# A change to a kernel

A Trainium2 kernel in Tile. Each change is traced through the code before it is run; then its result is given, and at the end why.

## The inputs

From the reference program:

~~~python
D_MODEL = 1024
BATCH = 1
SEQ = 256
DEPTH = 1
EPS = 1e-6
CONV_WIDTH = 4
N_BRANCHES = 3
GMLP_WIDTH = D_MODEL
GMLP_GROUPS = 8
GMLP_GROUP_DIM = GMLP_WIDTH // GMLP_GROUPS
GMLP_CHUNK = 128
LRU_WIDTH = D_MODEL
LRU_HEADS = 8
LRU_HEAD_DIM = LRU_WIDTH // LRU_HEADS
LRU_C = 8.0
SSD_WIDTH = D_MODEL
SSD_HEAD_DIM = 64
SSD_HEADS = SSD_WIDTH // SSD_HEAD_DIM
SSD_GROUPS = 4
SSD_HEADS_PER_GROUP = SSD_HEADS // SSD_GROUPS
SSD_STATE = 128
SSD_CHUNK = 128
SSD_CONV_DIM = SSD_WIDTH + 2 * SSD_GROUPS * SSD_STATE
MLP_HIDDEN = 4 * D_MODEL
GMLP_IN = 2 * GMLP_WIDTH
LRU_IN = 2 * LRU_WIDTH
SSD_IN = SSD_WIDTH + SSD_CONV_DIM + SSD_HEADS
GATE_IN = N_BRANCHES * D_MODEL
D_IN = GMLP_IN + LRU_IN + SSD_IN + GATE_IN
SPLIT_POINTS = (GMLP_IN,
                GMLP_IN + LRU_IN,
                GMLP_IN + LRU_IN + SSD_WIDTH,
                GMLP_IN + LRU_IN + SSD_WIDTH + SSD_CONV_DIM,
                GMLP_IN + LRU_IN + SSD_IN)
HEAD_DIM = 64
ATT_HEADS = 8
D_FF = 2816
def setup_inputs(seed=0):
    out = dict(first_inputs(seed))
    for name, value in second_inputs(seed + 1).items():
        if name != "x":
            out[name + "_2"] = value
    return out
def setup_inputs(seed=0):
    import zlib
    import numpy as np
    out = dict(_drawn_inputs(seed))
    spreads = {}
    factors = {'lru_b_r': 8.0,
     'lru_b_i': 6.653,
     'rwkv_w2_2': 2.798,
     'rwkv_k_k_2': 2.768,
     'rwkv_lnx_w_2': 3.679,
     'rwkv_lnx_b_2': 22.2,
     'ffn2_post_g_2': 3.543,
     'attn_out_g_2': 2.824,
     'rwkv_r_k_2': 2.892}
    for name, (base, spread) in spreads.items():
        noise = np.random.default_rng([zlib.crc32(name.encode()), seed]).standard_normal(out[name].shape)
        drawn = base * np.exp(spread * noise) if base else spread * noise
        out[name] = __import__('jax').numpy.asarray(drawn.astype(out[name].dtype))
    for name, factor in factors.items():
        out[name] = (out[name] * factor).astype(out[name].dtype)
    return out
~~~

## The kernel

This version passes the check below. Parts that the changes do not touch are left out, as marked.

~~~python
import numpy as np
from contextlib import ExitStack
import concourse.bass as bass
import concourse.tile as tile
from concourse import mybir
from concourse.masks import make_identity
from concourse._compat import with_exitstack
F = mybir.dt.float32
R = mybir.dt.float32r
I32 = mybir.dt.int32
AF = mybir.ActivationFunctionType
OP = mybir.AluOpType
# ... lines 13 to 19 stand in the diff
        self.nc = nc = tc.nc
        pool = lambda name, bufs: ctx.enter_context(tc.tile_pool(name=name, bufs=bufs))
        self.wrawp = pool("wraw", wraw)
        self.wspp = pool("wsp", wsp)
        self.cp = pool("cp", 1)
        self.bp = pool("bp", slots)
        self.sp = pool("sp", 1)
        self.dp = ctx.enter_context(tc.tile_pool(name="dp", bufs=1, space=bass.MemoryType.DRAM))
        self.ps = ctx.enter_context(tc.tile_pool(name="ps", bufs=4, space=bass.MemoryType.PSUM))
        self.n = 0
        self.chunks, self.loaded, self.taken, self.ahead, self.loading = [], [], 0, 1, iter(())
        self.ident = self.const([P, P], "ident")
        make_identity(nc, self.ident)
        self.neghalf = self.const([P, 8], "neghalf")
        nc.gpsimd.memset(self.neghalf, -0.5)
    def const(self, shape, name, dtype=F):
        return self.cp.tile(shape, dtype, name=name)
    def psum(self, name="b", tag="b"):
        self.n += 1
        return self.ps.tile([P, 512], F, tag=tag, name=f"{name}_{self.n}")
    def m4(self, shape, name, dtype=F):
        self.n += 1
        return self.bp.tile(shape, dtype, tag="m4", name=f"{name}_{self.n}")
    def m2(self, shape, name, dtype=F):
        self.n += 1
        return self.sp.tile(shape, dtype, tag="m2", name=f"{name}_{self.n}", bufs=8)
    def m1(self, shape, name, dtype=F):
        self.n += 1
        return self.sp.tile(shape, dtype, tag="m1", name=f"{name}_{self.n}", bufs=7)
    def sm(self, shape, name, dtype=F):
        self.n += 1
        return self.sp.tile(shape, dtype, tag="sm", name=f"{name}_{self.n}", bufs=16)
    def fpair(self, name, dtype=F):
        return [self.m4([P, 4, S], f"{name}{i}", dtype) for i in range(2)]
    def fhl(self, name):
        return self.fpair(name + "h", R), self.fpair(name + "l", R)
    def plan(self, chunks):
        self.chunks += chunks
    def take(self, *spec):
        if self.taken == len(self.chunks):
            self.chunks.append(spec)
        want = self.chunks[self.taken]
        assert want[0].tensor.name == spec[0].tensor.name and want[1:5] == spec[1:5], (want, spec)
        self.taken += 1
        while len(self.loaded) < min(self.taken + self.ahead, len(self.chunks)):
            self.load()
        self.finish()
        out, self.loaded[self.taken - 1] = self.loaded[self.taken - 1], None
        return out
    def load(self):
        self.finish()
        out = []
        self.loading = self.wstream(out, *self.chunks[len(self.loaded)])
        self.loaded.append(out)
        next(self.loading)
    def step(self):
        next(self.loading, None)
# ... lines 77 to 83 stand in the diff
        raw = self.wrawp.tile([P, kt, ncol], F, tag="raw", name=f"raw_{n}")
# ... lines 85 to 97 stand in the diff
        nc = self.nc
        wh, wl = w
        xh, xl = x
        for k in range(8):
            a = wh[:, k, :m]
            bh, bl = xh[k // 4][:, k % 4, :], xl[k // 4][:, k % 4, :]
            nc.tensor.matmul(out, a, bh, start=k == 0, stop=False)
            nc.tensor.matmul(out, a, bl, start=False, stop=False)
            nc.tensor.matmul(out, wl[:, k, :m], bh, start=False, stop=k == 7)
    def mm_t(self, out, ah, al, w, k, c0, n, start, stop):
        nc = self.nc
        wh, wl = w
        nc.tensor.matmul(out, ah, wh[:, k, c0:c0 + n], start=start, stop=False)
        nc.tensor.matmul(out, ah, wl[:, k, c0:c0 + n], start=False, stop=False)
        nc.tensor.matmul(out, al, wh[:, k, c0:c0 + n], start=False, stop=stop)
    def split(self, hi, lo, src, eng=None):
        nc = self.nc
        nc.scalar.activation(hi, src, AF.Copy)
# ... lines 116 to 122 stand in the diff
        for j in range(width // P):
            ps = self.psum("pf")[:, :S]
            self.mm_f(ps, units[j], x)
            yield j, ps
    def proj_f(self, w, c0, x, then, width=256):
        units = self.take(w, 0, 8, c0, width)
        ps = self.psum("pf")
        for j in range(width // P):
            self.mm_f(ps[:, j * S:(j + 1) * S], units[j], x)
        then(ps)
    def units_t(self, w, c0, x, out):
        xh, xl = x
        out += [self.psum("pt", "a") for _ in range(2)]
        for i in range(2):
            units = self.take(w, i * 512, 4, c0, 512)
            for u in range(2):
                for tok in range(2):
                    ts = slice(tok * P, (tok + 1) * P)
                    for k in (2 * u, 2 * u + 1):
                        self.mm_t(out[tok], xh[i][:, k, ts], xl[i][:, k, ts], units[u], k % 2, 0, 512,
                                  i == 0 and k == 0, i == 1 and k == 3)
                yield
    def proj_t(self, w, c0, x, then):
        ps = []
        for _ in self.units_t(w, c0, x, ps):
            pass
        for tok in range(2):
            then(ps[tok], tok)
    def junk(self, n):
        self.n += 1
        return self.sp.tile([P, n], mybir.dt.bfloat16, tag="m2", name=f"junk_{self.n}", bufs=8)
# ... lines 154 to 159 left out
    def sumsq(self, src, n=D):
        ss = self.sm([P, 1], "ss")
        self.nc.scalar.activation(self.junk(n), src, AF.Square, accum_out=ss)
        return ss
    def turned(self, src, q):
        tp = self.psum("tp")
        for i in range(4):
            self.nc.tensor.transpose(tp[:, i * P:(i + 1) * P], src[:, (q * 4 + i) * P:(q * 4 + i + 1) * P], self.ident)
        return tp
    def turned_split(self, tp, x, tok, q):
        ts = slice(tok * P, (tok + 1) * P)
        self.split(x[0][q][:, :, ts], x[1][q][:, :, ts], tp.rearrange("p (k t) -> p k t", t=P))
    def transposed(self, src, x, tok):
        for q in range(2):
            self.turned_split(self.turned(src, q), x, tok, q)
    def rstd2(self, ss):
        s = self.sm([P, 1], "s1")
        self.nc.vector.tensor_tensor(s, ss[:, 0:1], ss[:, 1:2], op=OP.add)
        return self.rstd_of(s, D, 1e-6)
    def squares(self, src):
        ss = self.sm([P, 2], "ss")
        for c in range(2):
            self.nc.scalar.activation(self.junk(512), src[c], AF.Square, accum_out=ss[:, c:c + 1])
            yield ss
    def scaled_x(self, h, r, gain, x, tok):
        xn = self.m4([P, D], "xn")
        tps = []
        for q in range(2):
            qs = slice(q * 512, (q + 1) * 512)
            self.nc.vector.scalar_tensor_tensor(xn[:, qs], h[:, qs], r, gain[:, qs], op0=OP.mult, op1=OP.mult)
            tps.append(self.turned(xn, q))
# ... lines 191 to 194 left out
    def norm_x(self, h, gain, x, tok):
        for ss in self.squares([h[:, :512], h[:, 512:]]):
            yield
        r = self.rstd2(ss)
        yield
        yield from self.scaled_x(h, r, gain, x, tok)
    def norm_f(self, h, gain):
        x = self.fhl("x")
        for tok in range(2):
            for _ in self.norm_x(h[tok], gain, x, tok):
                pass
        return x
    def added(self, h, acc, post=None, factor=1.0):
        nc = self.nc
        if post is not None:
            for ss in self.squares(acc):
                yield
            r = self.rstd2(ss)
            yield
        for c in range(2):
            cs = slice(c * 512, (c + 1) * 512)
            if post is None:
                nc.vector.tensor_tensor(h[:, cs], acc[c], h[:, cs], op=OP.add)
            else:
                f = self.m2([P, 512], "f")
                nc.vector.scalar_tensor_tensor(f, acc[c], r, post[:, cs], op0=OP.mult, op1=OP.mult)
                if factor == 1.0:
                    nc.vector.tensor_tensor(h[:, cs], h[:, cs], f, op=OP.add)
# ... lines 223 to 313 stand in the diff
        n = sum(r for _, _, r in specs)
        ng = -(-n // P)
        out = pool.tile([P, ng * P], F, name=name)
        stage = self.m1([P, ng, P], "stage")
        nc.gpsimd.memset(stage, 0.0)
        cols = {}
        at = 0
        for key, vec, rows in specs:
            cols[key] = at
            r = 0
            while r < rows:
                g, p0 = divmod(at + r, P)
                m = min(rows - r, P - p0)
                nc.gpsimd.dma_start(stage[p0:p0 + m, g, :],
                                    bass.AP(tensor=vec.tensor, offset=vec.offset + r * P, ap=[[P, m], [1, P]]))
                r += m
            at += rows
        for g in range(ng):
            tp = self.psum("pp")
            nc.tensor.transpose(tp[:, :P], stage[:, g, :], self.ident)
            nc.vector.tensor_copy(out[:, g * P:(g + 1) * P], tp[:, :P])
        return out, cols
    def softplus(self, x, p, n):
        nc = self.nc
        f = lambda s: (self.m1 if n > 64 else self.sm)([p, n], "sp" + s)
        e, s, q, acc = (f(c) for c in "abcd")
        nc.scalar.activation(e, x, AF.Abs)
        nc.scalar.activation(e, e, AF.Exp, scale=-1.0)
# ... lines 342 to 345 left out
        nc.vector.tensor_scalar(acc, q, 1.0 / 17, None, op0=OP.mult)
        for d in (15, 13, 11, 9, 7, 5, 3):
            nc.vector.scalar_tensor_tensor(acc, acc, 1.0 / d, q, op0=OP.add, op1=OP.mult)
        nc.vector.scalar_tensor_tensor(acc, acc, 1.0, s, op0=OP.add, op1=OP.mult)
        nc.vector.tensor_scalar(x, x, 0.0, None, op0=OP.max)
        nc.vector.scalar_tensor_tensor(x, acc, 2.0, x, op0=OP.mult, op1=OP.add)
    def conv(self, ps, dst, fb, wcol, bcol, nb):
        nc = self.nc
        pr = self.par
        tap = lambda k: pr[:, wcol + k * nb + fb:wcol + k * nb + fb + 1]
        nc.scalar.activation(dst, ps, AF.Identity, scale=tap(3), bias=pr[:, bcol + fb:bcol + fb + 1])
# ... lines 357 to 366 stand in the diff
        specs = [("scw", a["ssd_conv_w"], 64), ("scb", a["ssd_conv_b"], 16), ("lcw", a["lru_conv_w"], 32),
                 ("lcb", a["lru_conv_b"], 8), ("br", a["lru_b_r"], 8), ("bi", a["lru_b_i"], 8),
                 ("lam", a["lru_lambda"], 8), ("bg", a["b_gate"], 24)]
        self.par, self.col = self.load_params(specs, "par1", self.b1)
        x = self.norm_f(h, gain)
        self.causal = self.b1.tile([P, P], F, name="causal")
        nc.gpsimd.memset(self.causal, 1.0)
        nc.gpsimd.affine_select(out=self.causal, in_=self.causal, compare_op=OP.is_ge, fill=0.0, base=0,
                                pattern=[[1, P]], channel_multiplier=-1)
        yc = self.ssd(a, x)
# ... lines 377 to 415 stand in the diff
        col = self.col
        w_in = a["w_in"]
        v512 = lambda t: t.rearrange("p (h d) -> p h d", d=64)
        dtw = self.m1([P, 8, 16], "dtw")
        dth = self.m1([P, 8, 16], "dth", R)
        dtl = self.m1([P, 8, 16], "dtl", R)
        nc.gpsimd.dma_start(dtw, w_in[:, 7168:7184].rearrange("(k p) n -> p k n", p=P))
        self.split(dth, dtl, dtw)
        dp = self.psum("dt")
        self.mm_f(dp[:16, :S], (dth, dtl), x, m=16)
# ... lines 426 to 428 left out
        dskip = self.b1.tile([P, 16], F, name="dskip")
        nc.gpsimd.dma_start(dskip, bass.AP(tensor=a["ssd_d"].tensor, offset=a["ssd_d"].offset, ap=[[0, P], [1, 16]]))
# ... lines 431 to 440 left out
        for c in range(2):
            cc = slice(c * P, (c + 1) * P)
            nc.vector.tensor_tensor_scan(cs[:, cc], ones, adt[:, cc], 0.0, op0=OP.mult, op1=OP.add)
        csd = self.dp.tile([16, S], F, name="csd")
        nc.gpsimd.dma_start(csd, cs)
        tp = self.psum("dtT")
        for i, src in enumerate((dt, cs)):
            for c in range(2):
                nc.tensor.transpose(tp[:, (i * 2 + c) * 16:(i * 2 + c + 1) * 16], src[:, c * P:(c + 1) * P],
                                    self.ident[:16, :16])
        dcT = self.b1.tile([P, 4, 16], F, name="dcT")
        nc.vector.tensor_copy(dcT, tp[:, :64].rearrange("p (a h) -> p a h", h=16))
        dtT, csT = dcT[:, 0:2], dcT[:, 2:4]
        ecs = self.b1.tile([P, 16], F, name="ecs")
        nc.scalar.activation(ecs, csT[:, 1], AF.Exp)
        def stream_xbc(dst, chunks):
            for ch in chunks:
                def then(ps):
                    d = dst[:, (2 * ch) % 4:(2 * ch) % 4 + 2]
                    for j in range(2):
                        self.conv(ps[:, j * S:(j + 1) * S], d[:, j], 2 * ch + j, col["scw"], col["scb"], 16)
                    nc.scalar.activation(d, d, AF.Silu)
                self.proj_f(w_in, 5120 + ch * 256, x, then)
# ... lines 464 to 467 left out
        bT = self.m2([P, 512], "bT")
        tp = self.psum("bt")
        for g in range(4):
            nc.tensor.transpose(tp[:, g * P:(g + 1) * P], bF[:, g, :P], self.ident)
# ... lines 472 to 474 left out
        for c in range(2):
# ... lines 476 to 482 left out
            for q in range(2):
# ... lines 484 to 489 left out
                for i in range(8):
                    hd = q * 8 + i
# ... lines 492 to 502 left out
        for q in range(2):
# ... lines 504 to 506 left out
            for c in range(2):
                tp = self.psum("xt")
# ... lines 509 to 558 left out
    def lru(self, a, x):
        nc = self.nc
        col, par, w_in = self.col, self.par, a["w_in"]
# ... lines 562 to 567 left out
        wg = [self.m4([P, 8, P], f"wri{i}") for i in range(2)]
# ... lines 569 to 571 left out
        for q in range(2):
# ... lines 573 to 585 left out
            for dst, i, b in ((rg, 0, "br"), (ig, 1, "bi")):
                for e in range(2):
                    ps = self.psum("ri")
                    for j in range(2):
                        hd = 4 * q + 2 * e + j
# ... lines 591 to 611 left out
    def gmlp(self, a, x):
        nc = self.nc
        w_in = a["w_in"]
# ... lines 615 to 621 left out
        for q in range(2):
            tp = self.psum("ws")
# ... lines 624 to 632 left out
        for c in range(2):
# ... lines 634 to 641 left out
            nc.vector.tensor_scalar(v[c], v[c], mv[:, 0:1], rs, op0=OP.subtract, op1=OP.mult)
            nc.vector.tensor_tensor(v[c], v[c], lng, op=OP.mult)
            nc.vector.tensor_tensor(v[c], v[c], lnb, op=OP.add)
            for q in range(2):
                mp = self.psum("mx")
                for i in range(4):
                    g = q * 4 + i
                    nc.tensor.matmul(mp[:, i * P:(i + 1) * P], v[c][:, g * P:(g + 1) * P], wsT[:, g], start=True, stop=True)
                nc.vector.tensor_tensor(mixed[q][:, :, c * P:(c + 1) * P], mp.rearrange("p (g t) -> p g t", t=P),
                                        bsv[:, q * 4:q * 4 + 4], op=OP.add)
        ya = self.fhl("ya")
        for q in range(2):
            u = self.m4([P, 4, S], "u")
            for ch in range(2):
                self.proj_f(w_in, (2 * q + ch) * 256, x, lambda ps: nc.scalar.activation(
                    u[:, 2 * ch:2 * ch + 2], ps.rearrange("p (k t) -> p k t", t=S), AF.Gelu_apprx_tanh))
            nc.vector.tensor_tensor(u, mixed[q], u, op=OP.mult)
            self.split(ya[0][q], ya[1][q], u)
        return ya
    def merge(self, a, x, branches):
        nc = self.nc
        col, par, w_in = self.col, self.par, a["w_in"]
        merged = self.fpair("merged")
        mg = self.fhl("mg")
        for n, (b, yy, nm) in enumerate(branches):
            gts = self.fpair("gate")
            for ch in range(4):
# ... lines 669 to 673 left out
                self.proj_f(w_in, 7184 + b * 1024 + ch * 256, x, gate_then)
            for ch in range(4):
                def branch_then(ps):
                    bs = slice(2 * ch % 4, 2 * ch % 4 + 2)
# ... lines 678 to 684 left out
                    if n == 2:
                        self.split(mg[0][ch // 2][:, bs], mg[1][ch // 2][:, bs], m)
                self.proj_f(a[nm], ch * 256, yy, branch_then)
        return mg
# ... lines 689 to 702 stand in the diff
            hv = h[:, c * 512:(c + 1) * 512]
            nc.scalar.activation(k.junk(512), hv, AF.Square, accum_out=ss[0][:, c:c + 1])
            nc.vector.tensor_tensor(hv, hv, self.gfin[:, c * 512:(c + 1) * 512], op=OP.mult)
            nc.scalar.activation(k.junk(512), hv, AF.Square, accum_out=ss[1][:, c:c + 1])
            yield
        t, r = k.sm([P, 2], "t"), k.sm([P, 2], "r")
        for i in range(2):
            nc.vector.tensor_tensor(t[:, i:i + 1], ss[i][:, 0:1], ss[i][:, 1:2], op=OP.add)
        nc.vector.tensor_scalar(t, t, 1.0 / D, None, op0=OP.mult)
        nc.vector.tensor_scalar(t[:, 0:1], t[:, 0:1], 1e-6, None, op0=OP.add)
        nc.vector.reciprocal(r[:, 0:1], t[:, 0:1])
        nc.vector.tensor_scalar(t[:, 1:2], t[:, 1:2], r[:, 0:1], 1e-6, op0=OP.mult, op1=OP.add)
        nc.gpsimd.tensor_tensor(r, t, k.neghalf[:, :2], op=OP.pow)
        both = k.sm([P, 1], "both")
# ... lines 717 to 723 stand in the diff
ORDER = """
rrrrrrr rr r rr rr r rr aaaa r aaaa a r aaaa rr a
r a r a r a r a a r a r a a r a a r a
# ... lines 727 to 729 left out
r o r o r o r o r o r o r o r o r r
"""
class Block2:
# ... lines 733 to 748 stand in the diff
                    next(gens[c], None)
# ... lines 750 to 777 stand in the diff
        qkv = yield from self.att_proj(a, x)
        yield from self.att_mix(a, qkv, mix)
    def att_proj(self, a, x):
        nc = self.nc
        w = a["w_in"]
        rope = self.m1([P, 2, 2, 64], "rope")
        nc.sync.dma_start(rope, a["rope"].rearrange("c (t p) d -> p c t d", p=P))
        self.identr = self.mt([P, P], "identr", R)
        nc.vector.tensor_copy(self.identr, self.ident)
        qkT = []
        for i in range(2):
            T = self.m4([P, 4, S], "qkT"[i:i + 1] + "T")
            qkT.append(T)
            def rope_of(ps, tok):
                p4 = ps.rearrange("p (h s d) -> p h s d", s=2, d=32)
                c = rope[:, 0, tok].rearrange("p (s d) -> p s d", d=32).unsqueeze(1).to_broadcast([P, 8, 2, 32])
                q = self.m2([P, 512], "rq")
                q4 = q.rearrange("p (h s d) -> p h s d", s=2, d=32)
                t = self.m2([P, 512], "rt")
# ... lines 797 to 803 left out
            def turn(i, q, tok):
                tp = self.psum("qt", "a")
                for b in range(4):
                    nc.tensor.transpose(tp[:, b * P:(b + 1) * P], q[:, b * P:(b + 1) * P], self.ident)
                nc.scalar.activation(qkT[i][:, :, tok * P:(tok + 1) * P], tp.rearrange("p (b t) -> p b t", t=P), AF.Copy,
                                     scale=0.125 if i == 0 else 1.0)
            ps = []
            for u, _ in enumerate(self.units_t(w, i * 512, x, ps)):
                yield
            if i == 1:
                for tok in range(2):
                    turn(0, rq[tok], tok)
                yield
            rq = [rope_of(ps[tok], tok) for tok in range(2)]
        ps = []
        for u, _ in enumerate(self.units_t(w, 1024, x, ps)):
            yield
        v = self.m4([P, 2, 512], "va")
        for tok in range(2):
            nc.scalar.activation(v[:, tok], ps[tok], AF.Copy)
        raw = self.m2([P, 2, S], "mraw")
        nc.sync.dma_start(raw, a["masks"].rearrange("(t p) d -> p t d", p=P))
        self.mk = self.m4([P, 2, 2, S], "mk", R)
        self.split(self.mk[:, 0], self.mk[:, 1], raw)
        for tok in range(2):
            turn(1, rq[tok], tok)
        yield
        return qkT, v
    def att_mix(self, a, qkv, mix):
# ... lines 833 to 836 left out
        nc.sync.dma_start(og, bass.AP(tensor=g.tensor, offset=g.offset, ap=[[0, P], [1, 512]]))
# ... lines 838 to 840 left out
        def scores(u):
# ... lines 842 to 857 left out
            for j in range(2):
                hd = 2 * (2 * bp + j) + e
                nc.scalar.activation(p[:, j], s3[:, j], AF.Exp, bias=mx[:, j:j + 1], accum_out=den[qt][:, hd:hd + 1])
            work[u] = p
        def turn(u):
            p = work[u]
            tp = self.psum("pT", "a")
            for j in range(2):
                for kt in range(2):
                    nc.tensor.transpose(tp[:, (2 * j + kt) * P:(2 * j + kt + 1) * P], p[:, j, kt * P:(kt + 1) * P], self.ident)
            pT = work[u] = self.m2([P, 2, 2, P], "pT")
            nc.scalar.activation(pT, tp.rearrange("p (j k t) -> p j k t", j=2, k=2), AF.Copy)
        def values(u):
            qt, bp, e = u // 4, u // 2 % 2, u % 2
            for j in range(2):
                hd = 2 * (2 * bp + j) + e
# ... lines 874 to 891 left out
        def given(qt, on):
# ... lines 893 to 895 left out
            tp = self.psum("oT", "a")
            for b in range(4):
                nc.tensor.transpose(tp[:, b * P:(b + 1) * P], on[:, b * P:(b + 1) * P], self.ident)
            ts = slice(qt * P, (qt + 1) * P)
            self.split(mix[0][0][:, :, ts], mix[1][0][:, :, ts], tp.rearrange("p (b t) -> p b t", t=P))
        on = [None, None]
# ... lines 902 to 916 left out
        on[1] = normed(1)
# ... lines 918 to 921 left out
        ps = self.psum("hs")
# ... lines 923 to 933 left out
    def rwkv(self, a, x, mix):
# ... lines 935 to 941 left out
        c0 = self.sm([P, 16], "c0")
        nc.vector.tensor_tensor(c0[:, :15], par[:, col["mp"]:col["mp"] + 15], par[:, col["mn"]:col["mn"] + 15], op=OP.add)
# ... lines 944 to 954 left out
            nc.gpsimd.tensor_scalar(rkh[:, b], masks["heads"], pc("rk", b), 0.5, op0=OP.mult, op1=OP.mult)
        def shift(ps, dst, fb):
            nc.scalar.activation(dst, ps, AF.Copy, scale=c0[:, fb:fb + 1])
            nc.vector.scalar_tensor_tensor(dst[:, 1:], ps[:, :S - 1], pc("mp", fb), dst[:, 1:], op0=OP.mult, op1=OP.add)
# ... lines 959 to 961 left out
        for j, ps in self.units_f(w, 1536 + 1536, x):
# ... lines 963 to 966 left out
        for _, ps in self.units_f(w, 1536 + 1792, x, 128):
# ... lines 968 to 995 left out
        for i, _ in enumerate(stream(0, r, 0)):
# ... lines 997 to 1003 left out
        for i, _ in enumerate(stream(0, r, 1)):
# ... lines 1005 to 1008 left out
        for q, ps in enumerate(self.to_heads(n8)):
# ... lines 1010 to 1021 left out
        def prep(d):
# ... lines 1023 to 1026 left out
                nc.vector.tensor_tensor_scan(cs[:, b, rv], masks["first"][d][:, rv], sig[d][:, b, rv], 0.0,
                                             op0=OP.mult, op1=OP.add)
# ... lines 1029 to 1032 left out
            last = CH - 1 if d == 0 else 0
# ... lines 1034 to 1072 left out
        for lo, hi, win in ((0, 1, lambda b: vc[:, b, :P]), (2, 3, lambda b: vc[:, b, P:]), (1, 2, lambda b: vc[:, b, CH:CH + P]),
                            (3, 0, lambda b: vx[:, b].rearrange("p o s -> p (o s)"))):
            tp = self.psum("vT")
# ... lines 1076 to 1107 left out
        MT = self.wspp.tile([P, 32, 32], F, tag="whi", name="MT")
        MO = [self.m2([P, 16, 32], f"MO{d}") for d in range(2)]
        def gramm(d):
            pv = PV[d] = self.m4([P, 4, NC, CH], f"PV{d}")
            for q in range(2):
# ... lines 1113 to 1115 left out
                for j in range(2):
                    for e in range(2):
                        es = slice(64 * e, 64 * e + 64)
                        ps = self.psum("gr")
                        tp = self.psum("bkT")
# ... lines 1121 to 1157 left out
        for step in range(NC):
# ... lines 1159 to 1234 left out
        for q, ps in enumerate(self.to_heads(n8)):
# ... lines 1236 to 1239 left out
    def rwkv_masks(self):
# ... lines 1241 to 1253 left out
        first = self.mt([P, S + 1], "first")
# ... lines 1255 to 1257 left out
        heads = self.mt([P, P], "heads")
# ... lines 1259 to 1268 left out
        tp = self.psum("hT")
# ... lines 1270 to 1274 left out
    def inverse(self, MT, MO):
        nc = self.nc
        flat = lambda t: t.rearrange("p a b -> p (a b)")
        up = self.m2([P, 16, 32], "up")
        nc.vector.transpose(flat(up), flat(MT[:, 16:]))
        nc.scalar.activation(MT[:, 16:], up, AF.Copy)
        N = self.wspp.tile([P, 32, 32], F, tag="wlo", name="N")
        nc.vector.transpose(N, MT.rearrange("p n f -> p f n"))
        X = self.wspp.tile([P, 32, 32], F, tag="whi", name="X")
        nc.gpsimd.memset(X, 0.0)
        nc.gpsimd.memset(flat(X)[:, ::33], 1.0)
        tmp = self.m1([P, 256], "tmp")
        for j in range(31):
            r, w = 31 - j, j + 1
            t = tmp[:, :r * w].rearrange("p (r w) -> p r w", w=w)
# ... lines 1290 to 1292 left out
        A, B = N, X
        nc.vector.transpose(A.rearrange("p n f -> p f n"), X)
        nc.vector.transpose(flat(B), flat(A))
# ... lines 1296 to 1298 left out
        half = lambda e, hb: slice(64 * e + 32 * hb, 64 * e + 32 * hb + 32)
        for d in range(2):
            sb, tb = (0, 1) if d == 0 else (1, 0)
            ns = slice(16 * d, 16 * d + 16)
            Y, Xd = ((A, B) if d == 0 else (B, A))
# ... lines 1304 to 1308 left out
            Z = self.m2([P, 16, 32], f"Zm{d}")
            for e in range(2):
                nc.scalar.activation(Z[half(e, tb)], ps[half(e, tb)], AF.Copy)
            XT = self.m4([P, 16, CH], f"XT{d}")
            out.append(XT)
            parts.append((sb, tb, Y, Z))
# ... lines 1315 to 1328 left out
class Whole(Core, Block1, Block2):
    pass
@with_exitstack
def tile_kernel(ctx, tc, a, out):
    nc = tc.nc
    k = Whole(ctx, tc, slots=26)
    h = [k.const([P, D], f"h{i}") for i in range(2)]
# ... lines 1336 to 1351 stand in the diff
    pos = np.arange(S, dtype=np.float32)
    inv = np.float32(10000.0) ** (-np.arange(0, 64, 2, dtype=np.float32) / np.float32(64))
    ang = pos[:, None] * inv[None]
# ... lines 1355 to 1360 left out
def kernel(**inputs):
    from concourse import bacc as _bacc
    from concourse import mybir as _mybir
    from concourse import tile as _tile
    from concourse.bass_utils import run_bass_kernel_spmd as _run
# ... lines 1366 to 1373 left out
    for name, v in arrays.items():
        key = f"in_{name}_dram"
        aps[name] = nc.dram_tensor(key, v.shape, _mybir.dt.from_np(v.dtype), kind="ExternalInput").ap()
        feed[key] = v
    out = nc.dram_tensor("out_0_dram", (S, D), _mybir.dt.float32, kind="ExternalOutput").ap()
# ... lines 1379 to 1381 left out
    return np.asarray(r.results[0]["out_0_dram"]).reshape(1, S, D)
~~~

## The check

Each version is built for the chip and then run in the instruction-level simulator with its race detector on. The run must end, and the outputs must be finite and agree with the reference within bounds. A version can fail by a data race, a semaphore race, a deadlock, NaN or inf, wrong values, a read of memory that it has not written, or a refusal by the build. The simulator fills memory that was never written with NaN and refuses most reads of bytes that still belong to an earlier tile. Tile gives a tile its slot at its first write; tiles of one tag take their slots in the order in which the code first writes them, while other ready work may be reordered; a deadlock over slots is found when the kernel is built.

## Change 1, to the kernel above

~~~diff
--- before.py
+++ after.py
@@ -13,7 +13,8 @@
 P = 128
 S = 256
 D = 1024
-AFTER = "dww 00000 000 00 11 01 w 1w01 111111"
+HEAD = (("t", "tp"), ("tmp", "tm"))
+BETWEEN = "dddd" + "A" + "wwwww" + "0000" + "wwwww" + "B" + "wwwwwwwwww" + "tttttttt" + "11" + "tt" + "11"
 class Core:
     def __init__(self, ctx, tc, slots=26, wraw=2, wsp=5):
         self.tc = tc
@@ -77,7 +78,7 @@
     def finish(self):
         for _ in self.loading:
             pass
-    def wstream(self, out, w, r0, kt, c0, ncol, low=None):
+    def wstream(self, out, w, r0, kt, c0, ncol, opts=""):
         nc = self.nc
         self.n += 1
         n = self.n
@@ -85,13 +86,18 @@
         nc.sync.dma_start(raw, w[r0:r0 + kt * P, c0:c0 + ncol].rearrange("(k p) n -> p k n", p=P))
         yield
         for j in range(kt * ncol // 1024):
-            src = raw[:, :, j * P:(j + 1) * P] if kt == 8 else raw[:, j * kt // 2:(j + 1) * kt // 2]
-            shp = [P, 8, P] if kt == 8 else [P, kt // 2, ncol]
-            hi = self.wspp.tile(shp, R, tag="whi", name=f"whi_{n}_{j}")
-            lo = self.wspp.tile(shp, R, tag="wlo", name=f"wlo_{n}_{j}")
+            if kt == 8 and "t" not in opts:
+                src, shp = raw[:, :, j * P:(j + 1) * P], [P, 8, P]
+            else:
+                rows = 1024 // ncol
+                src, shp = raw[:, j * rows:(j + 1) * rows], [P, rows, ncol]
+            if "m" in opts:
+                hi, lo = self.m4(shp, "whi", R), self.m4(shp, "wlo", R)
+            else:
+                hi, lo = [self.wspp.tile(shp, R, tag=f"w{t}", name=f"w{t}_{n}_{j}") for t in ("hi", "lo")]
             nc.scalar.activation(hi, src, AF.Copy)
             yield
-            (nc.gpsimd if low else nc.vector).tensor_tensor(lo, src, hi.bitcast(F), op=OP.subtract)
+            (nc.gpsimd if "p" in opts else nc.vector).tensor_tensor(lo, src, hi.bitcast(F), op=OP.subtract)
             out.append((hi, lo))
             yield
     def mm_f(self, out, w, x, m=P):
@@ -116,7 +122,7 @@
         (eng or nc.vector).tensor_tensor(lo, src, hi.bitcast(F), op=OP.subtract)
     def bcast(self, vec, n=D):
         g = self.m4([P, n], "gain")
-        self.nc.gpsimd.dma_start(g, bass.AP(tensor=vec.tensor, offset=vec.offset, ap=[[0, P], [1, n]]))
+        self.nc.sync.dma_start(g, bass.AP(tensor=vec.tensor, offset=vec.offset, ap=[[0, P], [1, n]]))
         return g
     def units_f(self, w, c0, x, width=256):
         units = self.take(w, 0, 8, c0, width)
@@ -223,91 +229,156 @@
                 else:
                     nc.vector.scalar_tensor_tensor(h[:, cs], f, factor, h[:, cs], op0=OP.mult, op1=OP.add)
             yield
-    def both(self, steps, order):
-        E = mybir.EngineType
-        with self.tc.manual_schedule(engines={E.DVE, E.Activation, E.Pool}):
-            for c in order:
-                if c == "w":
-                    self.step()
-                elif c == "d" and len(self.loaded) < len(self.chunks):
-                    self.load()
-                elif c in "01":
-                    next(steps[int(c)], None)
-            for s in steps:
-                for _ in s:
-                    pass
-    def ffn_loop(self, n, up, wd, then):
-        acc = [[self.psum("acc", "a") for _ in range(2)] for _ in range(2)]
-        def down(s, ah, al, d, tok):
-            ts = slice(tok * P, (tok + 1) * P)
-            for c in range(2):
-                for k in range(2):
-                    self.mm_t(acc[tok][c], ah[:, k, ts], al[:, k, ts], d[k], 0, c * 512, 512,
-                              s == 0 and k == 0, s == n - 1 and k == 1)
-        prev = None
-        for s in range(n):
-            ac = up(s)
-            ah = self.m2([P, 2, S], "ah", R)
-            al = self.m2([P, 2, S], "al", R)
-            self.split(ah.rearrange("p k t -> p (k t)"), al.rearrange("p k t -> p (k t)"), ac)
-            if prev:
-                d = self.take(wd, (s - 1) * 256, 2, 0, 1024)
-                if s < n - 1:
-                    for tok in range(2):
-                        down(*prev, d, tok)
-                else:
-                    self.ahead = 0
-                    last = [(*prev, d), (s, ah, al, self.take(wd, s * 256, 2, 0, 1024))]
-            prev = (s, ah, al)
-            if s == n - 4:
-                then.load()
-        for tok in range(2):
-            for t in last:
-                down(*t, tok)
-        then(acc)
-        self.ahead = 1
-    def ffn_plan(self, n, ups, wd):
+    def weights(self, n):
+        n += self.taken
+        while len(self.loaded) < min(n, len(self.chunks)):
+            self.load()
+            yield
+            for _ in self.loading:
+                yield
+    def between(self, after, acc, downs, head=None):
+        gens = {"0": after.steps(0, acc[0]), "1": after.steps(1, acc[1]), "d": downs, "w": self.weights(4)}
+        if head:
+            gens["t"], gens["u"] = head(after.x, 0), head(after.x, 1)
+        for c in BETWEEN.replace("A", "0" * after.pre_steps).replace("B", "1" * after.pre_steps):
+            next(gens.get(c, iter(())), None)
+        for c in "d01tu":
+            for _ in gens.get(c, ()):
+                pass
+class Ffn:
+    def __init__(self, core, ups, wd, n, head=2, keep=3):
+        self.k, self.ups, self.wd, self.n, self.groups, self.keep = core, ups, wd, n, head, keep
+        self.glu = len(ups) == 2
+        per = 1 if self.glu else 2
+        first = head * per
+        self.heads = [list(range(j * per, (j + 1) * per)) for j in range(head)]
+        seq = [("D", s) for s in range(first - 1)]
+        for s in range(first, n):
+            seq += [("U", s), ("D", s - 1)]
+        self.seq = seq + [("D", n - 1)]
+        self.act = {}
+        self.units = {}
+        self.turned = None
+    def up_chunk(self, j, i, opts):
+        w = self.ups[i % len(self.ups)]
+        return w, 0, 8, (j if self.glu else 2 * j + i) * 256, 256, opts
+    def plan(self):
         out = []
-        for s in range(n + 1):
-            if s < n:
-                out += [(w, 0, 8, s * 256, 256) for w in ups]
-            if s:
-                out.append((wd, (s - 1) * 256, 2, 0, 1024))
+        for j in range(self.groups):
+            out += [self.up_chunk(j, i, HEAD[j][i]) for i in range(2)]
+        for kind, s in self.seq:
+            if kind == "U":
+                out += [(w, 0, 8, s * 256, 256, "") for w in self.ups]
+            else:
+                out.append((self.wd, s * 256, 2, 0, 1024, "m" if s >= self.n - self.keep else ""))
         return out
-    def ffn2nd(self, x, wg, wu, wd, then, ff=2816):
-        nc = self.nc
-        n = ff // 256
-        def up(s):
-            g = self.take(wg, 0, 8, s * 256, 256)
-            u = self.take(wu, 0, 8, s * 256, 256)
-            pg = self.psum("pg")
-            pu = self.psum("pu")
+    def hidden(self, s):
+        t = self.act[s] = self.k.m4([P, 4, S], f"act{s}", R)
+        return t
+    def head(self, x, tok):
+        k, nc = self.k, self.k.nc
+        ts = slice(tok * P, (tok + 1) * P)
+        for j in range(self.groups):
+            ps = k.psum("hd")
+            for i in range(2):
+                if tok == 0:
+                    self.units[j, i] = k.take(*self.up_chunk(j, i, ""))
+                un = self.units[j, i]
+                for q in range(2):
+                    for c in range(4):
+                        k.mm_t(ps[:, i * 256:(i + 1) * 256], x[0][q][:, c, ts], x[1][q][:, c, ts], un[q], c, 0, 256,
+                               q == 0 and c == 0, q == 1 and c == 3)
+                    yield
+                    if i == 0 and q == 1:
+                        self.turn()
+            width = 256 * len(self.heads[j])
+            sg = k.m2([P, width], "sg")
+            if self.glu:
+                nc.scalar.activation(sg, ps[:, :256], AF.Silu)
+                nc.vector.tensor_tensor(sg, ps[:, 256:], sg, op=OP.mult)
+            else:
+                nc.scalar.activation(sg, ps, AF.Relu)
+                nc.gpsimd.tensor_tensor(sg, sg, sg, op=OP.mult)
+            self.turned = j, sg, width, tok
+            yield
+    def turn(self):
+        if self.turned is None:
+            return
+        k, nc = self.k, self.k.nc
+        j, sg, width, tok = self.turned
+        self.turned = None
+        ts = slice(tok * P, (tok + 1) * P)
+        tp = k.psum("ht")
+        for b in range(width // P):
+            nc.tensor.transpose(tp[:, b * P:(b + 1) * P], sg[:, b * P:(b + 1) * P], k.ident)
+        for i, s in enumerate(self.heads[j]):
+            t = self.hidden(s) if tok == 0 else self.act[s]
+            k.split(t[:, :2, ts], t[:, 2:, ts], tp[:, i * 256:(i + 1) * 256].rearrange("p (k t) -> p k t", t=P))
+    def up(self, s, x):
+        k, nc = self.k, self.k.nc
+        ps = []
+        for w in self.ups:
+            un = k.take(w, 0, 8, s * 256, 256)
+            p = k.psum("pu")
             for j in range(2):
-                self.mm_f(pg[:, j * S:(j + 1) * S], g[j], x)
-            for j in range(2):
-                self.mm_f(pu[:, j * S:(j + 1) * S], u[j], x)
-            sg = self.m2([P, 512], "sg")
-            nc.scalar.activation(sg, pg, AF.Silu)
-            nc.vector.tensor_tensor(sg, pu, sg, op=OP.mult)
-            return sg
-        self.ffn_loop(n, up, wd, then)
+                k.mm_f(p[:, j * S:(j + 1) * S], un[j], x)
+            ps.append(p)
+        sg = k.m2([P, 512], "sg")
+        if self.glu:
+            nc.scalar.activation(sg, ps[0], AF.Silu)
+            nc.vector.tensor_tensor(sg, ps[1], sg, op=OP.mult)
+        else:
+            nc.scalar.activation(sg, ps[0], AF.Relu)
+            nc.gpsimd.tensor_tensor(sg, sg, sg, op=OP.mult)
+        t = self.hidden(s)
+        k.split(t[:, :2].rearrange("p k t -> p (k t)"), t[:, 2:].rearrange("p k t -> p (k t)"), sg)
+    def down(self, s, d, tok):
+        ts = slice(tok * P, (tok + 1) * P)
+        a = self.act[s]
+        for c in range(2):
+            for k in range(2):
+                self.k.mm_t(self.acc[tok][c], a[:, k, ts], a[:, 2 + k, ts], d[k], 0, c * 512, 512,
+                            s == 0 and k == 0, s == self.n - 1 and k == 1)
+    def body(self, x, after):
+        k = self.k
+        k.ahead = 1
+        self.last = len(k.chunks)
+        self.acc = [[k.psum("acc", "a") for _ in range(2)] for _ in range(2)]
+        self.kept = []
+        for kind, s in self.seq:
+            if kind == "U":
+                self.up(s, x)
+                continue
+            if s == self.n - self.keep:
+                after.load()
+            if s >= self.n - self.keep - 1:
+                k.ahead = min(2, self.last - k.taken - 1)
+            d = k.take(self.wd, s * 256, 2, 0, 1024)
+            self.down(s, d, 0)
+            if s < self.n - self.keep:
+                self.down(s, d, 1)
+            else:
+                self.kept.append((s, d))
+            self.turn()
+    def tail(self):
+        for s, d in self.kept:
+            self.down(s, d, 1)
+            yield
 class Residual:
-    def __init__(self, core, h, post, factor, pre=None, plan=(), order=AFTER):
-        self.k, self.h, self.post, self.factor, self.pre, self.plan, self.order = core, h, post, factor, pre, plan, order
+    def __init__(self, core, h, post, factor=1.0, pre=None, plan=()):
+        self.k, self.h, self.post, self.factor, self.pre, self.plan = core, h, post, factor, pre, plan
+        self.pre_steps = 5 if post is None else 8
     def load(self):
-        self.k.plan(self.plan)
-        self.gpost = self.k.bcast(self.post)
+        k = self.k
+        k.plan(self.plan)
+        self.gpost = None if self.post is None else k.bcast(self.post)
         if self.pre is not None:
-            self.gpre, self.x = self.k.bcast(self.pre), self.k.fhl("x")
-    def __call__(self, acc):
+            self.gpre, self.x = k.bcast(self.pre), k.fhl("x")
+    def steps(self, tok, acc):
         k = self.k
-        def steps(tok):
-            yield from k.added(self.h[tok], acc[tok], self.gpost, self.factor)
-            if self.pre is not None:
-                yield from k.norm_x(self.h[tok], self.gpre, self.x, tok)
-        k.both([steps(i) for i in range(2)], self.order)
-AFTER_PLAIN = "dww 00 000 00 1 0 1 0 11 w w 11"
-AFTER_END = "dww 00 0 00 1 0 1 0 w w 1"
+        yield from k.added(self.h[tok], acc, self.gpost, self.factor)
+        if self.pre is not None:
+            yield from k.norm_x(self.h[tok], self.gpre, self.x, tok)
 class Block1:
     def load_params(self, specs, name, pool):
         nc = self.nc
@@ -357,10 +428,10 @@
         for k in (2, 1, 0):
             d = 3 - k
             nc.vector.scalar_tensor_tensor(dst[:, d:], ps[:, :S - d], tap(k), dst[:, d:], op0=OP.mult, op1=OP.add)
-    def block1(self, h, a):
+    def block1(self, h, a, nxt):
         with self.tc.tile_pool(name="b1p", bufs=1) as self.b1:
-            return self.block1_in(h, a)
-    def block1_in(self, h, a):
+            return self.block1_in(h, a, nxt)
+    def block1_in(self, h, a, nxt):
         nc, tc = self.nc, self.tc
         w_in = a["w_in"]
         gain = self.bcast(a["norm_mix_g"])
@@ -377,39 +448,29 @@
         yb = self.lru(a, x)
         ya = self.gmlp(a, x)
         mg = self.merge(a, x, ((2, yc, "w_branch_c"), (1, yb, "w_branch_b"), (0, ya, "w_branch_a")))
-        gmlp = self.bcast(a["norm_mlp_g"])
-        x = self.fhl("x")
-        self.plan([(a["w_out"], i * 512, 4, n * 512, 512) for i in range(2) for n in range(2)])
-        self.plan(self.ffn_plan(16, [a["w_mlp_up"]], a["w_mlp_down"]))
+        mlp = Ffn(self, [a["w_mlp_up"]], a["w_mlp_down"], 16)
+        self.plan([(a["w_out"], i * 512, 4, n * 512, 512, "m" if i else "") for i in range(2) for n in range(2)])
+        after = Residual(self, h, None, pre=a["norm_mlp_g"], plan=mlp.plan())
+        after.load()
         acc = [[self.psum("wo", "a") for _ in range(2)] for _ in range(2)]
-        for i in range(2):
-            units = []
-            for n in range(2):
-                self.ahead = 0 if i and n else 1
-                units.append(self.take(a["w_out"], i * 512, 4, n * 512, 512))
-            for tok in range(2):
-                ts = slice(tok * P, (tok + 1) * P)
+        units = {}
+        def products(tok):
+            ts = slice(tok * P, (tok + 1) * P)
+            for i in range(2):
                 for n in range(2):
+                    if tok == 0:
+                        self.ahead = 1 if i * n == 0 else 0
+                        units[i, n] = self.take(a["w_out"], i * 512, 4, n * 512, 512)
                     for k in range(4):
-                        self.mm_t(acc[tok][n], mg[0][i][:, k, ts], mg[1][i][:, k, ts], units[n][k // 2], k % 2, 0, 512,
+                        self.mm_t(acc[tok][n], mg[0][i][:, k, ts], mg[1][i][:, k, ts], units[i, n][k // 2], k % 2, 0, 512,
                                   i == 0 and k == 0, i == 1 and k == 3)
-        def after(tok):
-            yield from self.added(h[tok], acc[tok])
-            yield from self.norm_x(h[tok], gmlp, x, tok)
-        self.both([after(i) for i in range(2)], AFTER_PLAIN)
-        self.ahead = 1
-        def up(s):
-            u = self.take(a["w_mlp_up"], 0, 8, s * 256, 256)
-            pu = self.psum("pu")
-            for j in range(2):
-                self.mm_f(pu[:, j * S:(j + 1) * S], u[j], x)
-            sg = self.m2([P, 512], "sg")
-            nc.scalar.activation(sg, pu, AF.Relu)
-            nc.gpsimd.tensor_tensor(sg, sg, sg, op=OP.mult)
-            return sg
-        end = BlockEnd(self, h, a["final_norm_g"], a["ffn1_pre_g_2"],
-                       self.ffn_plan(11, [a["ffn1_w_gate_2"], a["ffn1_w_up_2"]], a["ffn1_w_down_2"]))
-        self.ffn_loop(16, up, a["w_mlp_down"], end)
+                    yield
+        for _ in products(0):
+            pass
+        self.between(after, acc, products(1), mlp.head)
+        end = BlockEnd(self, h, a["final_norm_g"], a["ffn1_pre_g_2"], nxt.plan())
+        mlp.body(after.x, end)
+        self.between(end, mlp.acc, mlp.tail(), nxt.head)
         return end.x
     def ssd(self, a, x):
         nc = self.nc
@@ -689,14 +750,13 @@
 class BlockEnd:
     def __init__(self, core, h, fin, pre, plan):
         self.k, self.h, self.fin, self.pre, self.plan = core, h, fin, pre, plan
+        self.pre_steps = 3
     def load(self):
         k = self.k
         k.plan(self.plan)
         self.gfin, self.gpre, self.x = k.bcast(self.fin), k.bcast(self.pre), k.fhl("x")
-    def __call__(self, acc):
-        self.k.both([self.steps(i, self.h[i], acc[i]) for i in range(2)], AFTER_END)
-    def steps(self, tok, h, acc):
-        k = self.k
+    def steps(self, tok, acc):
+        k, h = self.k, self.h[tok]
         nc = k.nc
         ss = [k.sm([P, 2], "ss") for _ in range(2)]
         for c, _ in enumerate(k.added(h, acc)):
@@ -717,7 +777,7 @@
         nc.vector.tensor_tensor(both, r[:, 0:1], r[:, 1:2], op=OP.mult)
         yield
         yield from k.scaled_x(h, both, self.gpre, self.x, tok)
-        nc.scalar.activation(h, h, AF.Copy, scale=r[:, 0:1])
+        nc.gpsimd.tensor_scalar(h, h, r[:, 0:1], None, op0=OP.mult)
 NEG = -1e30
 CH = 64
 NC = S // CH
@@ -733,16 +793,17 @@
     def mix_plan(self, w, wo):
         return [(w, 0, 8, c, n) for c, n in ((3072, 256), (3328, 128), (2048, 256), (2304, 256), (1536, 256), (1792, 256),
                                              (2560, 256), (2816, 256))] + [
-            (w, i * 512, 4, c, 512, 1) for c in (0, 512, 1024) for i in range(2)] + [
-            (wo, i * 512, 4, n * 512, 512) for i in range(2) for n in range(2)]
-    def mix2(self, x, a, then):
+            (w, i * 512, 4, c, 512, "p") for c in (0, 512, 1024) for i in range(2)] + [
+            (wo, i * 512, 4, n * 512, 512, "m" if i else "") for i in range(2) for n in range(2)]
+    def mix2(self, x, a, after, nxt):
         w, wo = a["w_in"], a["w_out"]
-        with self.tc.tile_pool(name="mixp", bufs=1) as self.mp, self.tc.manual_schedule(engines={mybir.EngineType.PE}):
+        with self.tc.tile_pool(name="mixp", bufs=1) as self.mp:
+            self.ahead = 1
             mix = [[None, None], [None, None]]
             acc = [[None, None], [None, None]]
             rw = self.rwkv(a, x, mix)
             at = self.attention(a, x, mix)
-            out = self.w_out(wo, mix, acc, then)
+            out = self.w_out(wo, mix, acc, after)
             gens = dict(r=rw, a=at, o=out)
             for c in ORDER:
                 if c in gens:
@@ -750,28 +811,31 @@
             for g in (at, rw, out):
                 for _ in g:
                     pass
-    def w_out(self, w, mix, acc, then):
-        def products(i, n, tok, units):
-            ts = slice(tok * P, (tok + 1) * P)
-            if i == 0:
-                acc[tok][n] = self.psum("mo", "a")
-            for k in range(4):
-                self.mm_t(acc[tok][n], mix[0][i][:, k, ts], mix[1][i][:, k, ts], units[k // 2], k % 2, 0, 512,
-                          i == 0 and k == 0, i == 1 and k == 3)
-                yield
+        self.between(after, acc, self.w_out_last(mix, acc), nxt.head)
+    def products(self, i, n, tok, units, mix, acc):
+        ts = slice(tok * P, (tok + 1) * P)
+        if i == 0:
+            acc[tok][n] = self.psum("mo", "a")
+        for k in range(4):
+            self.mm_t(acc[tok][n], mix[0][i][:, k, ts], mix[1][i][:, k, ts], units[k // 2], k % 2, 0, 512,
+                      i == 0 and k == 0, i == 1 and k == 3)
+            yield
+    def w_out(self, w, mix, acc, after):
         for n in range(2):
             units = self.take(w, 0, 4, n * 512, 512)
             for tok in range(2):
-                yield from products(0, n, tok, units)
-        then.load()
-        units = [self.take(w, 512, 4, 0, 512)]
-        self.ahead = 0
-        units.append(self.take(w, 512, 4, 512, 512))
-        for tok in range(2):
-            for n in range(2):
-                yield from products(1, n, tok, units[n])
-        then(acc)
-        self.ahead = 1
+                yield from self.products(0, n, tok, units, mix, acc)
+        after.load()
+        self.last_units = []
+        for n in range(2):
+            self.ahead = 1 - n
+            self.last_units.append(self.take(w, 512, 4, n * 512, 512))
+            yield from self.products(1, n, 0, self.last_units[n], mix, acc)
+    def w_out_last(self, mix, acc):
+        for n in range(2):
+            for _ in self.products(1, n, 1, self.last_units[n], mix, acc):
+                pass
+            yield
     def mt(self, shape, name, dtype=F):
         return self.mp.tile(shape, dtype, name=name)
     def attention(self, a, x, mix):
@@ -1336,16 +1400,21 @@
     x = a["x"]
     for i in range(2):
         nc.sync.dma_start(h[i], x[i * P:(i + 1) * P])
-    x = k.block1(h, a)
     b = {n[:-2]: v for n, v in a.items() if n.endswith("_2")}
     b["rope"], b["masks"] = a["rope"], a["masks"]
-    w = lambda i: [b[f"ffn{i}_{n}"] for n in ("w_gate", "w_up", "w_down")]
-    end1 = Residual(k, h, b["ffn1_post_g"], 0.5, b["mix_pre_g"], k.mix_plan(b["w_in"], b["w_out"]))
-    k.ffn2nd(x, *w(1), end1)
-    end2 = Residual(k, h, b["mix_post_g"], 1.0, b["ffn2_pre_g"], k.ffn_plan(11, w(2)[:2], w(2)[2]))
-    k.mix2(end1.x, b, end2)
-    end3 = Residual(k, h, b["ffn2_post_g"], 0.5)
-    k.ffn2nd(end2.x, *w(2), end3)
+    ffn = [Ffn(k, [b[f"ffn{i}_w_gate"], b[f"ffn{i}_w_up"]], b[f"ffn{i}_w_down"], 11) for i in (1, 2)]
+    with tc.manual_schedule(engines={mybir.EngineType.PE}):
+        x = k.block1(h, a, ffn[0])
+        end = Residual(k, h, b["ffn1_post_g"], 0.5, b["mix_pre_g"], k.mix_plan(b["w_in"], b["w_out"]))
+        ffn[0].body(x, end)
+        k.between(end, ffn[0].acc, ffn[0].tail())
+        x = end.x
+        end = Residual(k, h, b["mix_post_g"], 1.0, b["ffn2_pre_g"], ffn[1].plan())
+        k.mix2(x, b, end, ffn[1])
+        x = end.x
+        end = Residual(k, h, b["ffn2_post_g"], 0.5)
+        ffn[1].body(x, end)
+        k.between(end, ffn[1].acc, ffn[1].tail())
     for i in range(2):
         nc.sync.dma_start(out[i * P:(i + 1) * P], h[i])
 def shape_constants():
~~~

### Trace

1. Hunks in order.
 - Constants: `HEAD` and `BETWEEN` replace `AFTER`.
 - `wstream`: `opts` replaces `low`. "t" gives row units, "m" puts units in tag m4 (26 slots of 4 KiB), "p" puts the subtraction on Pool.
 - `bcast` moves to the sync queue.
 - `both`, `ffn_loop` and `ffn2nd` become `weights`, `between` and class `Ffn`. These touch m4 `act` tiles, PSUM tags "a" and "b", m2 `sg`, whi/wlo and raw.
 - `Residual` and `BlockEnd` become `steps` generators with `pre_steps`.
 - `block1_in`: w_out is split per token, with the i=1 weights in m4.
 - `BlockEnd`: the last scaling of h goes to Pool.
 - `mix2` and `w_out`: token 1's i=1 products move after the mixp pool closes.
 - `tile_kernel`: PE is in manual order throughout.

2. Shapes of `wstream`. With kt=8, ncol=256 and "t", `rows = 1024 // ncol` is 4, so unit j holds raw rows 4j to 4j+3 as [P,4,256]. `head` uses `un[q], c` with `x[0][q][:, c, ts]`, which is contraction block 4q+c on both sides. kt=4, ncol=512 gives rows 2, the old `kt // 2`. kt=2, ncol=1024 gives rows 1, matching `d[k], 0, c * 512`. `take` compares `want[1:5]`, so the opts field is not compared. Shapes agree.

3. Plan order against take order. With 11 stages, per=1 and first=2, so the sequence is D0, U2, D1, ..., U10, D9, D10. With 16, per=2 and first=4: D0, D1, D2, U4, D3, ..., U15, D14, D15. `plan` lists the four head chunks first and `head` takes them for tok 0 in the same j,i order. For plain, chunk 2j+i fills columns i*256 and `heads[j]` is [2j, 2j+1]. For glu, i=0 is the gate and i=1 the up, as `Silu` on `ps[:, :256]` expects. D1 in glu needs act1; its last turn for token 1 runs in `self.turn()` after D0. Plain acts 2 and 3 are likewise finished after D0, before D2. Every act is written before it is read.

4. Trips of `between`. A 256-column chunk takes five w's (load, hi, lo, hi, lo), so 5+5+10 load four chunks. A plain `Residual` yields 2+2+1=5 before `scaled_x`, with a post gain 2+1+2+2+1=8, `BlockEnd` 2+1=3. These equal `pre_steps`. Lines 191-194 of `scaled_x` are left out, so its yield count is not visible. Does head 't' read x before token 0 is split? Only if "0000" were too few; even then the order would be wrong only if the omitted lines yield more than four times. The old `AFTER` gave token 0 further steps in the same way, and the drain completes both tokens before 'u'. Nothing printed shows more than four.

5. PSUM. `hd` holds two accumulation groups in one bank. Do they interfere? The Trainium skill's PSUM page says a starting matmul clears the bank's written bits, not its data. The i=0 group has had its last matmul before i=1 starts, so its sums stay. Tag "b" at its fullest: after eight t's one `hd` is live, then "11" adds two `tp`; "tt" ends the `hd`, "11" splits. `ht` is read out within `turn`. That is at most 4. Tag "a": `acc` uses four banks, one per tok,c, and the next body's D0 write follows all reads by `added`.

6. Whi slots (5). At D7 of glu, ahead is 2, so U9g and U9u are loaded: 2+2+2=6 units before D7's products in the code. Can the sixth write wait for ever? It waits for `down(7, ...)`, whose act7 and weights are already written and which precedes U9's matmuls on PE. Only PE is manual, so ACT may do other work. It frees.

7. After ffn1, `weights(4)` loads mix chunks of 2+1+2+2=7 units, two above 5. Units 6 and 7 wait for chunk 3072, used first in rwkv. PE work before that is transposes of xn, parameters and masks, none of which reads a whi unit. Raw has two slots and chunk 2 finishes its units within the five, so raw does not lock either.

8. m4 slots (26). At block1's end: mg 4 + gain 1 + w_out 8 = 13; after "dddd" the mg and w_out tiles are free, leaving gain 1 + x 4 + xn 1, then head weights 8 and acts 4, about 18. End of glu body: x 4 + acts 3 + D8..D10 12 + gains 2 = 21, then `tail` frees 15 before the new x and xn. Plain body: the same 21. Ahead at the end: D15 gets `min(2, 0)` = 0, and U15 with ahead 2 reaches exactly D15, so the next plan is not pulled in early.

9. Mix. The take of w_out's n=1 half now loads four m4 tiles for i=1 while rwkv may be running, where before they went to whi/wlo. rwkv's live m4 tiles stand in left-out lines, so the count cannot be formed. The printed yields of i=0 stay 16, so i=1 starts at the same place as before.

10. Token 1's products read `mix` after the mixp `with` ends. The allocation of `mix` is left out. Its uses `mix[0][0][:, :, ts]` have the [P,4,S] form of m4 pairs, and `bp` stays open; nothing printed puts it in mixp.

11. Operands. Pool's `tensor_scalar(h, h, r[:, 0:1], ...)` is SBUF only, and so is Pool's square of `sg`; the skill's bar on Pool touching PSUM is not met. `tensor_tensor(sg, ps[:, 256:], sg)` has one PSUM input. Does the Pool scaling overtake reads of h? It follows `scaled_x` in the code, and the tracked dependencies of h order it, also against the next `added`. A broadcast source for the sync DMA is a plain copy.

12. Removed waits. The manual order of DVE, ACT and Pool in `both` was scheduling, not synchronisation; data dependencies remain tracked. `tail` gives token 1 its missing D products in order, with stop at s = n-1, and "dddd" exhausts three kept stages before `added` reads `acc[1]`. `both` and `ffn2nd` have no printed caller left.

13. Weighing. No printed line gives a fault. The riskiest new access is w_out's i=1 weights in m4 during rwkv, whose count is unseen; a lock over slots would be the likeliest failure. In the FFN transitions `tail` and `products(1)`, run first by "dddd", close the count. The forecast is a pass.

Verdict before the run: it passes the check (chance of passing: 70 in 100).

### Result

The version passed the check.

## Why change 1 passed

A near version deadlocked:

~~~text
DeadlockException: Deadlock detected!
Tile whi_884_1_9928 (needed by I-9930, InstActivation from kernel.py::98) is waiting for a slot of tag 'whi' of pool 'wsp' (bufs=5); all of that tag's slots are held by whi_867_0_9824, whi_867_1_9828, whi_880_0_9897, whi_880_1_9901, whi_884_0_9924.
Tile raw_928_10246 (needed by I-10247, InstDMACopy from kernel.py::86) is waiting for a slot of tag 'raw' of pool 'wraw' (bufs=2); all of that tag's slots are held by raw_884_9922, raw_927_10236.
If the tiles on a line above must be live at the same time, raise bufs= for their tag or give some of them another tag.
  line 1446, in kernel: with _tile.TileContext(nc) as tc:
~~~

From that version to this one:

~~~diff
--- before.py
+++ after.py
@@ -795,5 +795,5 @@
                                              (2560, 256), (2816, 256))] + [
             (w, i * 512, 4, c, 512, "p") for c in (0, 512, 1024) for i in range(2)] + [
-            (wo, i * 512, 4, n * 512, 512) for i in range(2) for n in range(2)]
+            (wo, i * 512, 4, n * 512, 512, "m" if i else "") for i in range(2) for n in range(2)]
     def mix2(self, x, a, after, nxt):
         w, wo = a["w_in"], a["w_out"]
@@ -834,5 +834,7 @@
     def w_out_last(self, mix, acc):
         for n in range(2):
-            yield from self.products(1, n, 1, self.last_units[n], mix, acc)
+            for _ in self.products(1, n, 1, self.last_units[n], mix, acc):
+                pass
+            yield
     def mt(self, shape, name, dtype=F):
         return self.mp.tile(shape, dtype, name=name)
~~~

The tightest place is the transition out of `mix2`, where `between` runs "dddd", loads head weights, then runs token 0's head matmuls, with PE in manual order.

In the near version `w_out_last` yielded once per k: 4 yields for each n, 8 in all. "dddd" therefore ran only n=0, and the n=1 matmuls were left to the final drain, behind the head's matmuls on PE. Its i=1 `w_out` units also sat in whi.

By the name counts, 867 is likely the n=1 half of i=1, and 880 and 884 the head chunks "t" and "tp". Then 867_0, 867_1, 880_0, 880_1 and 884_0 fill the five slots. 884_1 waits for 867, whose last readers stand behind head matmuls that read 884_1. The wait for raw_928 follows from it: raw_884 stays held until 884_1 is made.

The passing `w_out_last` drains each `products` before its `yield`, so two d's exhaust it, and `"m" if i else ""` takes these units out of whi. The rule, from the code and the message: a slot's last reader must not stand behind work that needs that slot. Either edit alone likely breaks this cycle (not run). With the old yields, `added` would also have read `acc[1][1]` before its last products; not run.

On a chip. No chip run of this version is shown, and a pass in the simulator leaves that open.

The trace in hindsight. The forecast was right. Step 13 decided it, naming "dddd" as what runs the remaining products first; step 12 counted this for `tail` alone, with 3 yields. The trace never counted `w_out_last`, whose 2 yields fit into four d's, and that is the count the near version broke. Step 4 rested on the left-out end of `scaled_x`, step 9 on rwkv's unseen m4 tiles and step 10 on the allocation of `mix`. The pass settles those for the simulator, including the slot doubt of step 9.

To carry over. When generators are interleaved by a fixed string with PE in manual order, count each generator's yields against its letters. Work left for the drain keeps its weight slots while earlier PE work may need them.
